# A change to a kernel

A Trainium2 kernel in Tile for eight cores. Each change is traced through the code before it is run; then its result is given, and at the end why.

## The inputs

From the reference program:

~~~python
D_MODEL = 1024
BATCH = 1
SEQ = 2048
DEPTH = 1
N_MIXERS = 2
N_LRU = (DEPTH + N_MIXERS - 1) // N_MIXERS
N_SSD = DEPTH // N_MIXERS
CONV_W = 4
EPS = 1e-6
LRU_WIDTH = D_MODEL
LRU_HEADS = 8
LRU_BLOCK = LRU_WIDTH // LRU_HEADS
LRU_C = 8.0
SSD_D_INNER = 2 * D_MODEL
SSD_HEAD_DIM = 64
SSD_HEADS = SSD_D_INNER // SSD_HEAD_DIM
SSD_GROUPS = 4
SSD_HPG = SSD_HEADS // SSD_GROUPS
SSD_STATE = 128
SSD_CHUNK = 128
SSD_CONV_DIM = SSD_D_INNER + 2 * SSD_GROUPS * SSD_STATE
SSD_IN_DIM = SSD_D_INNER + SSD_CONV_DIM + SSD_HEADS
N_EXPERTS = 16
N_EXPERT_GROUPS = 4
EXPERTS_PER_GROUP = N_EXPERTS // N_EXPERT_GROUPS
TOP_K = 2
D_EXPERT = D_MODEL // 4
kernel_name = "hybrid_rglru_ssd_grouped_moe_adaln"
~~~

The reference program's inputs, by name, type and shape, before any split over the cores:

~~~text
x: bfloat16 [1, 2048, 1024]
c: bfloat16 [1, 1024]
ada_w: bfloat16 [1, 1024, 6144]
ada_b: bfloat16 [1, 6144]
norm1_g: bfloat16 [1, 1024]
norm2_g: bfloat16 [1, 1024]
lru_w_in: bfloat16 [1, 1024, 2048]
lru_conv_w: bfloat16 [1, 4, 1024]
lru_conv_b: bfloat16 [1, 1024]
lru_wa: bfloat16 [1, 8, 128, 128]
lru_ba: bfloat16 [1, 1024]
lru_wx: bfloat16 [1, 8, 128, 128]
lru_bx: bfloat16 [1, 1024]
lru_lambda: bfloat16 [1, 1024]
lru_w_out: bfloat16 [1, 1024, 1024]
ssd_w_in: bfloat16 [0, 1024, 5152]
ssd_conv_w: bfloat16 [0, 4, 3072]
ssd_conv_b: bfloat16 [0, 3072]
ssd_dt_bias: bfloat16 [0, 32]
ssd_a_log: bfloat16 [0, 32]
ssd_d: bfloat16 [0, 32]
ssd_norm_g: bfloat16 [0, 2048]
ssd_w_out: bfloat16 [0, 2048, 1024]
router_w: bfloat16 [1024, 16]
router_b: bfloat16 [16]
moe_w_gate: bfloat16 [1, 16, 1024, 256]
moe_w_up: bfloat16 [1, 16, 1024, 256]
moe_w_down: bfloat16 [1, 16, 256, 1024]
final_norm_g: bfloat16 [1024]
~~~

## The kernel

This version passes the check below. Parts that the changes do not touch are left out, as marked.

~~~python
import math
import concourse.bass as bass
from concourse import mybir
BF = mybir.dt.bfloat16
F32 = mybir.dt.float32
I32 = mybir.dt.int32
AF = mybir.ActivationFunctionType
OP = mybir.AluOpType
AX = mybir.AxisListType
EIGHT = ("core_a", "core_b", "hbm")
GROUPS = [list(range(8))]
EPS = 1e-6
TILES = (6, 14)
BATCHES = ((3,), (2, 2, 2, 1))
def input_shard_spec():
    return {
        "lru_conv_w": (None, None, EIGHT),
        "lru_conv_b": (None, EIGHT),
        "lru_wa": (None, EIGHT, None, None),
        "lru_ba": (None, EIGHT),
        "lru_wx": (None, EIGHT, None, None),
        "lru_bx": (None, EIGHT),
        "lru_lambda": (None, EIGHT),
    }
def kernel(tc, ins, outs):
    nc = tc.nc
    out = outs[0]
    pid = nc.partition_id()
    eid = pid // 2
    half = pid % 2
    V, S, G, T = nc.vector, nc.scalar, nc.gpsimd, nc.tensor
    ET = mybir.EngineType
    with (
        tc.sbuf_pool(name="const", bufs=1) as cp,
        tc.sbuf_pool(name="wts", bufs=1) as wp,
        tc.sbuf_pool(name="big", bufs=1) as bp,
        tc.sbuf_pool(name="small", bufs=2) as sp,
        tc.tile_pool(name="dr", bufs=1, space=bass.MemoryType.DRAM) as dp,
        tc.psum_pool(name="ps", bufs=4) as pp,
        tc.psum_pool(name="pa", bufs=2) as ap_,
        tc.psum_pool(name="pt", bufs=2) as tp,
        tc.manual_schedule(engines={ET.PE, ET.Activation, ET.DVE, ET.Pool, ET.SP}),
    ):
        def bank(name):
            return pp.tile([128, 512], F32, name=name, tag="bank")
        def abank(name):
            return ap_.tile([128, 512], F32, name=name, tag="acc")
        def tbank(name):
            return tp.tile([128, 8, 128], BF, name=name, tag="tbank")
        def gate(dst, src):
            V.tensor_copy(dst, src)
        x = ins["x"][0]
        adaw = ins["ada_w"][0].rearrange("(p k) n -> p k n", p=128)
        v = nc.vector
        mx_pool = tc.sbuf_pool(name="mx", bufs=1)
        mp = mx_pool.__enter__()
        xt = []
        xv = x.rearrange("(h s r i) n -> h s r i n", h=2, s=2, r=8)
        ct = cp.tile([128, 8], BF, name="ct")
        def load_x(h):
            t = bp.tile([128, 1024], BF, name=f"x{h}")
            for s in range(2):
                nc.sync.dma_start(out=t[s * 64 : s * 64 + 64, :], in_=xv[h, s, bass.ds(pid, 1)].rearrange("o i n -> (o i) n"))
            xt.append(t)
        S.preload_act_table_set("natural_log_exp_and_others")
        rowsA = cp.tile([16, 128], BF, name="rowsA")
        rowsB = cp.tile([8, 128], BF, name="rowsB")
        warm = cp.tile([128, 1], F32, name="warm")
        V.memset(warm[:], 0.0)
        ones = cp.tile([128, 128], BF, name="ones")
        V.memset(ones[:], 1.0)
        mhalf = cp.tile([128, 1], F32, name="mhalf")
        V.memset(mhalf[:], -0.5)
        epst = cp.tile([128, 1], F32, name="epst")
        V.memset(epst[:], EPS)
        lnh = cp.tile([128, 1], F32, name="lnh")
        V.memset(lnh[:], math.log(0.5))
        identf = cp.tile([128, 128], F32, name="identf")
        G.memset(identf[:], 1.0)
        G.affine_select(out=identf[:], in_=identf[:], compare_op=OP.is_equal, fill=0.0, base=0, pattern=[[-1, 128]], channel_multiplier=1)
        ident = cp.tile([128, 128], BF, name="ident")
        V.tensor_copy(ident[:], identf[:])
        load_x(0)
        S.dma_start(out=ct[:], in_=ins["c"][0].rearrange("(p k) -> p k", p=128))
        adabA = cp.tile([1, 256], BF, name="adabA")
        S.dma_start(out=adabA[:], in_=ins["ada_b"][:, bass.ds(pid * 256, 256)])
        S.activation(warm[:], warm[:], AF.Exp)
        S.dma_start(out=rowsA[0:8, :], in_=ins["norm1_g"][0].rearrange("(k p) -> k p", p=128))
        S.dma_start(out=rowsA[8:16, :], in_=ins["norm2_g"][0].rearrange("(k p) -> k p", p=128))
        adaA = mp.tile([128, 8, 256], BF, name="adaA", tag="ada")
        nc.sync.dma_start(out=adaA[:], in_=adaw[:, :, bass.ds(pid * 256, 256)])
        load_x(1)
        win = mp.tile([128, 8, 2, 128], BF, name="win", tag="win")
        winv = ins["lru_w_in"][0].rearrange("(k p) (t f) -> p k t f", p=128, t=2)
        for t in (1, 0):
            nc.sync.dma_start(out=win[:, :, t, :], in_=winv[:, :, t, bass.ds(pid * 128, 128)])
        for n, nm in ((0, "lru_conv_w"), (4, "lru_conv_b"), (5, "lru_ba"), (6, "lru_bx"), (7, "lru_lambda")):
            src = ins[nm][0] if n == 0 else ins[nm][:, :]
            (G if n in (4, 5, 6) else nc.sync).dma_start(out=rowsB[n : n + src.shape[0], :], in_=src)
        wax = mp.tile([128, 2, 128], BF, name="wax")
        goff = pid * 256 + 2048 + eid // 2 * 2048
        adab = cp.tile([1, 256], BF, name="adab")
        adabB = cp.tile([1, 256], BF, name="adabB")
        rb = cp.tile([1, 16], BF, name="rb")
        rw = cp.tile([128, 8, 16], BF, name="rw")
        def late_loads():
            nc.sync.dma_start(out=wax[:, 0, :], in_=ins["lru_wa"][0, 0])
            nc.sync.dma_start(out=wax[:, 1, :], in_=ins["lru_wx"][0, 0])
            nc.sync.dma_start(out=adab[:], in_=ins["ada_b"][:, bass.ds(goff, 256)])
            nc.sync.dma_start(out=adabB[:], in_=ins["ada_b"][:, bass.ds(pid * 256 + 3072, 256)])
            nc.sync.dma_start(out=rb[:], in_=ins["router_b"].rearrange("(o e) -> o e", o=1))
            nc.sync.dma_start(out=rw[:], in_=ins["router_w"].rearrange("(k p) e -> p k e", p=128))
        def rstd_from(ss, name):
            ms = sp.tile([128, 1], F32, name=f"ms_{name}", tag="ms")
            V.tensor_scalar(ms[:], ss, 1.0 / 1024, EPS, OP.mult, OP.add)
            r = sp.tile([128, 1], F32, name=f"r_{name}", tag="rstd")
            G.tensor_tensor(r[:], ms[:], mhalf[:], OP.pow)
            return r
        hA = [bp.tile([128, 2, 4096], BF, name=f"hA{h}", tag=f"H{h}") for h in range(2)]
        modA = cp.tile([128, 8, 2], F32, name="modA")
        modB = cp.tile([128, 8, 2], F32, name="modB")
        g12 = cp.tile([128, 2, 1024], BF, name="g12")
        Vall = cp.tile([128, 8, 16], BF, name="Vall")
        yr = [bp.tile([128, 8, 128], BF, name=f"yr{h}") for h in range(2)]
        x1d = dp.tile([2048, 1024], BF, name="x1d")
        meta = cp.tile([128, 16, 10], BF, name="meta")
        def send_in(cc, sems, o, i, **kw):
            r = sems.pop(0)
            inc = cc.remote_dma_broadcast_einops(o, i, remote_sem=r, **kw)
            cc.wait_inc(r, inc, acquire=[o])
        def coll(stream, o, i, **kw):
            send_in(rcc, rsems, o, i, **kw)
        cneg = cp.tile([128, 8], F32, name="cneg")
        cond = cp.tile([128, 8], BF, name="cond")
        S.activation(cneg[:], ct[:], AF.Exp, scale=-1.0)
        V.tensor_scalar(cneg[:], cneg[:], 1.0, None, OP.add)
        V.reciprocal(cneg[:], cneg[:])
        V.tensor_tensor(cond[:], cneg[:], ct[:], OP.mult)
        def mod_cols(w, brow, name):
            mps = bank(f"modp{name}")
            for n in range(2):
                for k in range(8):
                    T.matmul(mps[:, n : n + 1], lhsT=w[:, k, n * 128 : n * 128 + 128], rhs=cond[:, k : k + 1], start=(k == 0), stop=False)
                T.matmul(mps[:, n : n + 1], lhsT=brow[0:1, n * 128 : n * 128 + 128], rhs=ones[0:1, 0:1], start=False, stop=True)
            own = cp.tile([128, 2], F32, name=f"mod_own{name}")
            V.tensor_copy(own[:], mps[:, 0:2])
            return own
        def normed(h):
            junk = sp.tile([128, 1024], BF, name="junk", tag="junk", bufs=1)
            ss = sp.tile([128, 1], F32, name="ss", tag="ss")
            S.activation(junk[:], xt[h][:], AF.Square, accum_out=ss[:])
            r = rstd_from(ss[:], f"n1{h}")
            xn = sp.tile([128, 1024], BF, name="xn", tag="xn")
            V.tensor_scalar(xn[:], xt[h][:], r[:], None, OP.mult)
            return xn
        hn = []
        with tc.collective(replica_groups=GROUPS, shared_outs=[hA[0][:], hA[1][:], modA[:]], sems=5, stream="a") as cc:
            sems = list(cc.sems)
            def gather_x(h, xn, between=None):
                pt = tbank(f"pt{h}")
                for k in range(8):
                    T.transpose(pt[:, k, :], xn[:, k * 128 : (k + 1) * 128], ident[:])
                own = mp.tile([128, 2, 8, 64], BF, name=f"own{h}")
                for q in range(2):
                    V.tensor_copy(own[:, q], pt[:, :, q * 64 : q * 64 + 64])
                    send_in(cc, sems, hA[h][:, q].rearrange("p (r f) -> p r f", r=8), own[:, q].rearrange("p k t -> p (k t)"), repeat="R p f -> S p R f")
                    if between is not None and q == 0:
                        between()
                    hn.append(hA[h][:, q].rearrange("p (r k t) -> p r k t", r=8, k=8))
            xTt = []
            def flip_x(h):
                pt = pp.tile([128, 8, 128], BF, name=f"xT{h}", tag="bank")
                for k in range(8):
                    T.transpose(pt[:, k, :], xt[h][:, k * 128 : (k + 1) * 128], ident[:])
                t = mp.tile([128, 8, 128], BF, name=f"xTt{h}")
                S.copy(t[:], pt[:])
                xTt.append(t)
            xn0 = normed(0)
            flip_x(0)
            def send_mod():
                mA = mod_cols(adaA, adabA, "A")
                send_in(cc, sems, modA[:], mA[:], repeat="R p f -> S p R f")
            gather_x(0, xn0, send_mod)
            late_loads()
            xn1 = normed(1)
            flip_x(1)
            for _ in range(2):
                wp_ = bank("wp_")
                T.matmul(wp_[:], lhsT=win[:, 0, 1, :], rhs=win[:, 0:4, 1, :], start=True, stop=True)
            gather_x(1, xn1)
        mid = tc.collective(replica_groups=GROUPS, shared_outs=[g12[:], modB[:], Vall[:], yr[0][:], yr[1][:], x1d[:, :], meta[:]], sems=11, stream="r")
        rcc = mid.__enter__()
        rsems = list(rcc.sems)
        iota = cp.tile([128, 128], I32, name="iota")
        G.iota(iota[:], pattern=[[1, 128]], base=0, channel_multiplier=0)
        pidx = cp.tile([128, 1], I32, name="pidx")
        G.iota(pidx[:], pattern=[[1, 1]], base=0, channel_multiplier=1)
        qi = cp.tile([128, 16], I32, name="qi")
        G.iota(qi[:], pattern=[[1024, 2], [64, 8]], base=0, channel_multiplier=0)
        thi = cp.tile([128, 8, 4, 17], I32, name="thi")
        G.iota(thi[:], pattern=[[0, 8], [0, 4], [128, 17]], base=0, channel_multiplier=0)
        trif = cp.tile([128, 128], F32, name="trif")
        G.memset(trif[:], 1.0)
        G.affine_select(out=trif[:], in_=trif[:], compare_op=OP.is_ge, fill=0.0, base=0, pattern=[[1, 128]], channel_multiplier=-1)
        ltg = cp.tile([128, 4, 4], F32, name="ltg")
        G.memset(ltg[:], 1.0)
        G.affine_select(out=ltg[:], in_=ltg[:], compare_op=OP.is_gt, fill=0.0, base=0, pattern=[[1, 4], [-1, 4]], channel_multiplier=0)
        condr = mp.tile([128, 8, 128], BF, name="condr")
        G.tensor_copy(condr[:], cond[:, :, None].to_broadcast([128, 8, 128]))
        thr = cp.tile([128, 8, 4, 17], F32, name="thr")
        G.tensor_copy(thr[:], thi[:])
        G.affine_select(out=thr[:, 0:4], in_=thr[:, 0:4], compare_op=OP.is_gt, fill=1e9, base=0, pattern=[[1, 4], [-1, 4], [0, 17]], channel_multiplier=0)
        G.affine_select(out=thr[:, 4:8], in_=thr[:, 4:8], compare_op=OP.is_equal, fill=1e9, base=0, pattern=[[1, 4], [-1, 4], [0, 17]], channel_multiplier=0)
# ... lines 214 to 219 left out
        cols = cp.tile([128, 24], F32, name="cols")
# ... lines 221 to 223 left out
        a1 = cp.tile([128, 8], F32, name="a1")
        V.scalar_tensor_tensor(a1[:], shsc[:, 8:16], 1.0, cols[:, 0:8], OP.add, OP.mult)
        b1 = cp.tile([128, 8], BF, name="b1")
        V.tensor_copy(b1[:], shsc[:, 0:8])
        wins = mp.tile([128, 8, 2, 128], BF, name="wins")
        binc = cp.tile([128, 2], F32, name="binc")
        def scaled_in(t):
            for k in range(8):
                V.tensor_scalar(wins[:, k, t], win[:, k, t], a1[:, k : k + 1], None, OP.mult)
            bps = bank("bps")
            for k in range(8):
                T.matmul(bps[:, 0:1], lhsT=win[:, k, t, :], rhs=b1[:, k : k + 1], start=(k == 0), stop=(k == 7))
            V.tensor_copy(binc[:, t : t + 1], bps[:, 0:1])
        scaled_in(1)
        hba = cp.tile([128, 2], F32, name="hba")
        V.tensor_scalar(hba[:], cols[:, 21:23], 0.5, None, OP.mult)
        lam = cols[:, 23:24]
        ab = cp.tile([128, 1], F32, name="ab")
        S.activation(ab[:], lam, AF.Abs)
        ex = cp.tile([128, 1], F32, name="ex")
        S.activation(ex[:], ab[:], AF.Exp, scale=-1.0)
        lnv = cp.tile([128, 1], F32, name="lnv")
        S.activation(lnv[:], ex[:], AF.Ln, bias=1.0)
        mx = cp.tile([128, 1], F32, name="mx")
        V.tensor_scalar(mx[:], lam, -1.0, 0.0, OP.mult, OP.max)
        c1 = cp.tile([128, 1], F32, name="c1")
        V.tensor_scalar(c1[:], lnv[:], mx[:], -4.0, OP.add, OP.mult)
        c1b = cp.tile([128, 1], F32, name="c1b")
        V.tensor_scalar(c1b[:], c1[:], -2.0**-22, None, OP.add)
        diag = mp.tile([128, 4, 128], BF, name="diag")
        for k in range(4):
            V.tensor_scalar(diag[:, k, :], ident[:], cols[:, 16 + k : 17 + k], None, OP.mult)
        xbr = mp.tile([128, 3 + 2048], BF, name="xbr")
        V.memset(xbr[:, 0:3], 0.0)
        yT = [mp.tile([128, 8, 2, 64], BF, name=f"yT{h}") for h in range(2)]
# ... lines 259 to 261 left out
        def inproj(s, t):
            if t:
                p = tp.tile([128, 512], F32, name="px", tag="tbank")
            else:
                p = pgs[s] = bank("pg")
            for k in range(8):
                T.matmul(p[:], lhsT=wins[:, k, t, :], rhs=hn[s][:, :, k, :], start=(k == 0), stop=(k == 7))
            if t:
                pxs[s] = p
        def pre(s):
            c0 = 3 + s * 512
            V.tensor_scalar(xbr[:, c0 : c0 + 512], pxs[s][:], binc[:, 1:2], None, OP.add)
        def gelu(s):
            gel[s] = mp.tile([128, 512], BF, name="gel", bufs=4)
            S.activation(gel[s][:], pgs[s][:], AF.Gelu_apprx_tanh, bias=binc[:, 0:1])
        def conv(s):
            c0 = s * 512
            pc = bank("pc")
            for k in range(4):
                T.matmul(pc[:], lhsT=diag[:, k, :], rhs=xbr[:, c0 + k : c0 + k + 512], start=(k == 0), stop=(k == 3))
            pcs[s] = pc
        def biased(s):
            pc = pcs[s]
            xbs[s] = mp.tile([128, 512], BF, name="xb", bufs=2)
            V.tensor_scalar(xbs[s][:], pc[:], cols[:, 20:21], None, OP.add)
        def gates(s):
            pr, pi = abank("pr"), abank("pi")
            T.matmul(pr[:], lhsT=wax[:, 0, :], rhs=xbs[s][:], start=True, stop=True)
            T.matmul(pi[:], lhsT=wax[:, 1, :], rhs=xbs[s][:], start=True, stop=True)
            prs[s] = (pr, pi)
        def tanhs(s):
            pr, pi = prs[s]
            trs[s] = mp.tile([128, 512], F32, name="tr", bufs=2)
            ti = mp.tile([128, 512], BF, name="ti", bufs=2)
            S.activation(trs[s][:], pr[:], AF.Tanh, scale=0.5, bias=hba[:, 0:1])
            S.activation(ti[:], pi[:], AF.Tanh, scale=0.5, bias=hba[:, 1:2])
            tis[s] = ti
        def gated(s):
            ti = tis[s]
            ixs[s] = mp.tile([128, 512], BF, name="ix", bufs=2)
            V.scalar_tensor_tensor(ixs[s][:], ti[:], 1.0, xbs[s][:], OP.add, OP.mult)
        def decay(s):
            avs[s] = mp.tile([128, 512], F32, name="av", bufs=2)
            S.activation(avs[s][:], trs[s][:], AF.Exp, scale=c1[:], bias=c1b[:])
        def squared(s):
            ws[s] = mp.tile([128, 512], F32, name="w", bufs=2)
            V.scalar_tensor_tensor(ws[s][:], avs[s][:], 1.0 - 2.0**-23, avs[s][:], OP.min, OP.mult)
        def sqrt(s):
            S.activation(ws[s][:], ws[s][:], AF.Ln, scale=-1.0, bias=1.0)
            sqs[s] = mp.tile([128, 512], BF, name="sq", bufs=2)
            S.activation(sqs[s][:], ws[s][:], AF.Exp, scale=0.5, bias=lnh[:])
        hss = {}
        def bv(s):
            b = mp.tile([128, 512], BF, name="bv", bufs=2)
            V.tensor_tensor(b[:], ixs[s][:], sqs[s][:], OP.mult)
            return b
        def scan(s, b):
            hss[s] = mp.tile([128, 512], BF, name="hs", bufs=2)
            V.tensor_tensor_scan(hss[s][:], avs[s][:], b[:], 0.0 if s == 0 else hss[s - 1][:, 511:512], OP.mult, OP.add)
        def out_gate(s):
            V.tensor_tensor(yT[s // 2][:, :, s % 2, :], hss[s][:].rearrange("p (r t) -> p r t", r=8), gel[s][:].rearrange("p (r t) -> p r t", r=8), OP.mult)
        def recur(s):
            scan(s, bv(s))
            out_gate(s)
        def exchange(h):
            coll("y", yr[h][:], yT[h][:].rearrange("p r s t -> p r (s t)"), rearrange="R p S f -> S p R f")
        def table(name):
            S.preload_act_table_set(name)
        LNEXP, GELU, SILU = "natural_log_exp_and_others", "gelu_apprx_tanh_and_others", "silu_and_others"
# ... lines 331 to 333 left out
        adaG = mp.tile([128, 8, 256], BF, name="adaG", tag="ada")
        adaB = mp.tile([128, 8, 256], BF, name="adaB", tag="win")
        wown = mp.tile([128, 1024], BF, name="wown")
        wov = ins["lru_w_out"][0].rearrange("(k p) n -> p k n", p=128)
        wout = wp.tile([128, 8, 1024], BF, name="wout", tag="W")
        wgu = wp.tile([128, 4, 8, 512], BF, name="wgu")
        wd = wp.tile([128, 4, 2, 1024], BF, name="wd")
        fg = cp.tile([128, 1024], BF, name="fg")
        def load_out(q, src):
            gate(wout[0:1, q * 4, 0:1], src)
            nc.sync.dma_start(out=wout[:, q * 4 : q * 4 + 4], in_=wov[:, q * 4 : q * 4 + 4])
        def load_down(g, src):
            gate(wd[0:1, g, 0, 0:1], src)
            nc.sync.dma_start(out=wd[:, g], in_=ins["moe_w_down"][0, bass.ds(eid + 4 * g, 1)].rearrange("o (k p) d -> p (o k) d", p=128))
        def load_up(g, n, src):
            gate(wgu[0:1, g, 0, n * 256 : n * 256 + 1], src)
            nc.sync.dma_start(out=wgu[:, g, :, n * 256 : n * 256 + 256], in_=ins[("moe_w_gate", "moe_w_up")[n]][0, bass.ds(eid + 4 * g, 1)].rearrange("o (k p) f -> p (o k) f", p=128))
        def fold_g2(g, k, e=V):
            e.tensor_tensor(wd[:, g, k], wd[:, g, k], g12[:, 1, :], OP.mult)
        pre(0)
        first = xbr[0:1, 3:4]
        gate(adaG[0:1, 0, 0:1], first)
        nc.sync.dma_start(out=adaG[:], in_=adaw[:, :, bass.ds(goff, 256)])
        gate(adaB[0:1, 0, 0:1], first)
        nc.sync.dma_start(out=adaB[:], in_=adaw[:, :, bass.ds(pid * 256 + 3072, 256)])
        gate(wown[0:1, 0:1], first)
        nc.sync.dma_start(out=wown[:], in_=ins["lru_w_out"][0, bass.ds(pid * 128, 128), :])
        load_out(0, first)
        load_out(1, first)
        inproj(0, 0)
        gelu(0)
# ... lines 365 to 378 left out
        iotaf = cp.tile([128, 128], F32, name="iotaf")
        V.tensor_copy(iotaf[:], iota[:])
        iotab = cp.tile([128, 128], BF, name="iotab")
        V.tensor_copy(iotab[:], iota[:])
        tri = cp.tile([128, 128], BF, name="tri")
        V.tensor_copy(tri[:], trif[:])
        lt = cp.tile([128, 4, 4, 4], F32, name="lt")
        V.tensor_copy(lt[:], ltg[:, None, :, :].to_broadcast([128, 4, 4, 4]))
        tki_ = cp.tile([128, 2], I32, name="tki_")
        V.tensor_single_scalar(tki_[:, 0:1], pidx[:], 63, OP.bitwise_and)
        V.tensor_single_scalar(tki_[:, 1:2], pidx[:], 6, OP.logical_shift_right)
        tkf = cp.tile([128, 2], F32, name="tkf")
        V.tensor_copy(tkf[:], tki_[:])
        V.tensor_scalar(tkf[:, 1:2], tkf[:, 1:2], 512.0, None, OP.mult)
        tokB = cp.tile([128, 16], F32, name="tokB")
        V.tensor_copy(tokB[:], qi[:])
        V.tensor_scalar(tokB[:], tokB[:], tkf[:, 1:2], None, OP.add)
        p31i = cp.tile([128, 1], I32, name="p31i")
        V.tensor_single_scalar(p31i[:], pidx[:], 31, OP.bitwise_and)
        p31 = cp.tile([128, 1], F32, name="p31")
        V.tensor_copy(p31[:], p31i[:])
        selz = cp.tile([128, 224], BF, name="selz")
        V.memset(selz[:], 0.0)
        V.tensor_scalar(selz[:, 96:128], iotaf[:, 0:32], p31[:], None, OP.is_equal)
        rst0 = cp.tile([128, 4, 16], F32, name="rst0")
        V.memset(rst0[:], 1.0)
        V.memset(rst0[:, :, 0:1], 0.0)
        rst1 = cp.tile([128, 4, 8], F32, name="rst1")
        V.tensor_copy(rst1[:], rst0[:, :, 0:8])
        trim = cp.tile([128, 128], BF, name="trim")
# ... lines 409 to 414 left out
        for k in range(8):
            T.matmul(gps[:, 0:256], lhsT=condr[:, k, :], rhs=adaG[:, k, :], start=(k == 0), stop=False)
        T.matmul(gps[:, 0:256], lhsT=ones[0:1, :], rhs=adab[0:1, :], start=False, stop=True)
        decay(0)
        decay(1)
        squared(0)
        g12o = cp.tile([128, 256], BF, name="g12o")
        V.tensor_copy(g12o[:], gps[:, 0:256])
        coll("m", g12[:].rearrange("p g (r f) -> p (g r) f", r=4), g12o[:], repeat="R p f -> S p R f")
        squared(1)
        load_down(1, avs[0][0:1, 0:1])
# ... lines 426 to 435 left out
        mB = mod_cols(adaB, adabB, "B")
        coll("m", modB[:], mB[:], repeat="R p f -> S p R f")
        load_down(2, mB[0:1, 0:1])
        wt = pp.tile([128, 8, 128], BF, name="wt", tag="bank")
# ... lines 440 to 451 left out
        woT = mp.tile([128, 8, 128], BF, name="woT")
# ... lines 453 to 457 left out
        a2 = cp.tile([128, 8], F32, name="a2")
        V.scalar_tensor_tensor(a2[:], shsc2[:, 8:16], 1.0, cols[:, 8:16], OP.add, OP.mult)
        b2 = cp.tile([128, 8], F32, name="b2")
        V.tensor_copy(b2[:], shsc2[:, 0:8])
        def halves(f, hl):
            V.tensor_copy(hl[:, :, 0, :], f[:])
            V.tensor_tensor(hl[:, :, 1, :], f[:], hl[:, :, 0, :], OP.subtract)
        rwf = cp.tile([128, 8, 16], F32, name="rwf")
        V.tensor_tensor(rwf[:], rw[:], a2[:, :, None].to_broadcast([128, 8, 16]), OP.mult)
        rwbf = mp.tile([128, 8, 16], F32, name="rwbf")
# ... lines 468 to 471 left out
        rwg = cp.tile([128, 8, 16], BF, name="rwg")
        V.tensor_tensor(rwg[:], rwf[:], g1p[:, 0:8, None].to_broadcast([128, 8, 16]), OP.mult)
        gated(3)
        rwh = cp.tile([128, 8, 2, 16], BF, name="rwh")
        halves(rwf, rwh)
        rwb = mp.tile([128, 8, 2, 16], BF, name="rwb")
# ... lines 478 to 484 left out
        vown = cp.tile([128, 16], BF, name="vown")
        V.tensor_copy(vown[:], vps[:, 0:16])
        coll("m", Vall[:], vown[:], repeat="R p f -> S p R f")
        lbp = bank("lbp")
        T.matmul(lbp[:, 0:256], lhsT=ones[:], rhs=rwb[:].rearrange("p k a e -> p (k a e)"), start=True, stop=True)
# ... lines 490 to 499 left out
        lb = cp.tile([128, 16], F32, name="lb")
        V.tensor_reduce(lb[:], lbp[:, 0:272].rearrange("p (k e) -> p e k", e=16), AX.X, OP.add)
        for h in range(2):
            t = cp.tile([128, 16], F32, name=f"xl{h}")
# ... lines 504 to 510 left out
        def residual(h, n):
            if n == 0:
                x1bs[h] = bp.tile([128, 1024], BF, name=f"x1b{h}")
                ss2s[h] = sp.tile([128, 2], F32, name="ss2")
# ... lines 515 to 523 left out
        def add_residual(h, n):
            x1b, po = x1bs[h], pos_[h, n]
            c = slice(n * 512, n * 512 + 512)
            t1 = sp.tile([128, 512], F32, name="t1")
            V.tensor_tensor(t1[:], po[:], g12[:, 0, c], OP.mult)
            V.tensor_tensor(x1b[:, c], t1[:], xt[h][:, c], OP.add)
        def squares(h, n):
            c = slice(n * 512, n * 512 + 512)
            junk = sp.tile([128, 1024], BF, name="junk", tag="junk", bufs=1)
            S.activation(junk[:, c], x1bs[h][:, c], AF.Square, accum_out=ss2s[h][:, n : n + 1])
        def send_rows(h, q):
            coll("r", x1d[h * 1024 + q * 512 : h * 1024 + q * 512 + 512].rearrange("(r i) n -> r i n", r=8), x1bs[h][q * 64 : q * 64 + 64], repeat="R i n -> S R i n")
        mts = {}
        def route(h, fill=()):
            fill = list(fill)
            lp, ss2 = lps[h], ss2s[h]
            ss = sp.tile([128, 1], F32, name="ss", tag="ss")
            V.tensor_reduce(ss[:], ss2[:], AX.X, OP.add)
            r = sp.tile([128, 1], F32, name=f"r_n2{h}", tag="rstd")
            S.activation(r[:], ss[:], AF.Ln, scale=1.0 / 1024, bias=epst[:])
            S.activation(r[:], r[:], AF.Exp, scale=-0.5)
            lg = sp.tile([128, 16], F32, name="lg")
            V.tensor_tensor(lg[:], lp[:, 0:16], xl[h][:], OP.add)
            if fill:
                fold_g2(*fill.pop(0))
            yield 4
            V.scalar_tensor_tensor(lg[:], lg[:], r[:], lb[:], OP.mult, OP.add)
            yield
            nm = sp.tile([128, 1], F32, name="nm")
            V.tensor_reduce(nm[:], lg[:], AX.X, OP.max, negate=True)
            e = sp.tile([128, 4, 4], F32, name="e")
            S.activation(e[:].rearrange("p g e -> p (g e)"), lg[:], AF.Exp, bias=nm[:])
            if fill:
                fold_g2(*fill.pop(0))
            yield 3
            shp = [128, 4, 4, 4]
            gt = sp.tile(shp, F32, name="gt4")
            ge = sp.tile(shp, F32, name="ge4")
# ... lines 562 to 564 left out
            mt = mts[h] = sp.tile([128, 10], BF, name="mt")
# ... lines 566 to 572 left out
            rk = sp.tile([128, 4, 4], F32, name="rk4")
            V.tensor_reduce(rk[:], gt[:], AX.X, OP.add)
            yield
            top = sp.tile([128, 4, 4], F32, name="top")
            V.scalar_tensor_tensor(top[:], rk[:], 1.5, e[:], OP.is_lt, OP.mult)
            yield
            gs = sp.tile([128, 4], F32, name="gs")
            V.tensor_reduce(gs[:], top[:], AX.X, OP.add)
            yield
            gm = sp.tile([128, 1], F32, name="gm")
            V.tensor_reduce(gm[:], gs[:], AX.X, OP.max)
            yield
            eq = sp.tile([128, 4], F32, name="eq")
# ... lines 586 to 588 left out
            cum = sp.tile([128, 4], F32, name="cum")
            V.tensor_tensor_scan(cum[:], ones[:, 0:4], eq[:], 0.0, OP.mult, OP.add)
            yield
            ohf = sp.tile([128, 4], F32, name="ohf")
# ... lines 593 to 597 left out
            g4 = sp.tile([128, 4], F32, name="g4")
            V.tensor_reduce(g4[:], top[:].rearrange("p g e -> p e g"), AX.X, OP.add)
            yield
            V.tensor_scalar(mt[:, 4:8], g4[:], gm[:], None, OP.mult)
            coll("r", meta[:, h * 8 : h * 8 + 8], mt[:], repeat="R p f -> S p R f")
            yield
        def run(*gens):
            todo = [[g, 0] for g in gens]
            while todo:
                for it in list(todo):
                    if it[1]:
                        it[1] -= 1
                        continue
                    r = next(it[0], "end")
                    if r == "end":
                        todo.remove(it)
                    elif isinstance(r, int):
                        it[1] = r
        def chain(*gens):
            for g in gens:
                yield from g
        def folds(*gk):
            for g, k in gk:
                yield 4
                fold_g2(g, k)
# ... lines 623 to 640 left out
        def second_half():
            scan(3, bv3)
            yield
            out_gate(3)
            exchange(1)
            send_rows(0, 0)
            yield
# ... lines 648 to 659 left out
        gate(fg[0:1, 0:1], x1bs[1][0:1, 0:1])
        nc.sync.dma_start(out=fg[:], in_=ins["final_norm_g"].rearrange("(o n) -> o n", o=1).to_broadcast([128, 1024]))
        def rest_of_second():
            yield 3
            add_residual(1, 1)
            squares(1, 1)
            yield 5
            yield from route(1)
        mx_pool.__exit__(None, None, None)
        with tc.sbuf_pool(name="moe", bufs=1) as kp:
            rA = bp.tile([128, 8, 1024], BF, name="rA", tag="H0")
            rB = kp.tile([128, 2, 1024], BF, name="rB")
            recv = [rA[:, j] for j in range(8)] + [rB[:, j] for j in range(2)]
            ogA = bp.tile([128, 8, 1024], BF, name="ogA", tag="H1")
            ogB = wp.tile([128, 8, 1024], BF, name="ogB", tag="W")
            ogC = kp.tile([128, 4, 1024], BF, name="ogC")
            ogs = [[ogA[:, 0:6]], [ogB[:, 0:4], ogB[:, 4:8], ogC[:], ogA[:, 6:8]]]
            tkd = [dp.tile([128, n], I32, name=f"tkd{i}") for i, n in enumerate(TILES)]
            left = cp.tile([128, 16, 4], BF, name="left")
            def sort(ps):
                NT, Q = TILES[ps], (8, 16)[ps]
                NJ = NT // 2
# ... lines 682 to 684 left out
                W = 4 * Q
# ... lines 686 to 690 left out
                inc = kp.tile([128, 4, Q], F32, name=f"inc{ps}")
# ... lines 692 to 694 left out
                cmp = kp.tile([128, R, 4, I1 - I0], F32, name=f"cmp{ps}")
                V.tensor_tensor(cmp[:], inc[:, None, :, Q - 1 : Q].to_broadcast([128, R, 4, I1 - I0]), thr[:, 0:R, :, I0:I1], (OP.is_ge, OP.is_gt)[ps])
                yield
                base = kp.tile([128, R], F32, name=f"base{ps}")
                V.tensor_reduce(base[:], cmp[:].rearrange("p r g i -> p r (g i)"), AX.X, OP.add)
                yield
                rank_ = kp.tile([128, 4, Q], F32, name=f"rank{ps}")
                V.tensor_tensor(rank_[:], cmt, inc[:], OP.add)
                yield
                pm = kp.tile([128, 4, Q], F32, name=f"pm{ps}")
                V.scalar_tensor_tensor(pm[:], base[:, 0:4, None].to_broadcast([128, 4, Q]), 128.0, rank_[:], OP.mult, OP.add)
                yield
                if ps == 0:
                    lim = kp.tile([128, 4], F32, name="lim")
                    lim2 = kp.tile([128, 4], F32, name="lim2")
# ... lines 710 to 712 left out
                    ok = kp.tile([128, 4, Q], F32, name="ok")
                    V.tensor_tensor(ok[:], rank_[:], lim2[:, :, None].to_broadcast([128, 4, Q]), OP.is_le)
                    yield
                    V.tensor_tensor(ok[:], ok[:], oh, OP.mult)
                    yield
                    V.tensor_tensor(pm[:], pm[:], ok[:], OP.mult)
                    yield
                else:
                    V.tensor_tensor(pm[:], pm[:], oh, OP.mult)
                    yield
                pos = kp.tile([128, Q], F32, name=f"pos{ps}")
                V.tensor_reduce(pos[:], pm[:].rearrange("p g q -> p q g"), AX.X, OP.add)
                yield
                posi = kp.tile([128, Q], I32, name=f"posi{ps}")
                V.tensor_scalar(posi[:], pos[:], -1.0, None, OP.add)
                yield
                hl = kp.tile([128, 2, Q], I32, name=f"hl{ps}")
                V.tensor_single_scalar(hl[:, 1], posi[:], 127, OP.bitwise_and)
                yield
                V.tensor_single_scalar(hl[:, 0], posi[:], 7, OP.logical_shift_right)
                yield
                hlb = kp.tile([128, 2, Q], BF, name=f"hlb{ps}")
                V.tensor_copy(hlb[:], hl[:])
                yield
                ahot = kp.tile([128, Q, NT], BF, name=f"ahot{ps}")
                V.tensor_tensor(ahot[:], iotab[:, None, 0:NT].to_broadcast([128, Q, NT]), hlb[:, 0, :, None].to_broadcast([128, Q, NT]), OP.is_equal)
                yield
                val = kp.tile([128, Q, 6], BF, name=f"val{ps}")
                G.tensor_copy(val[:, :, 0:1], m[:, :, bass.ds(4 + eid, 1)])
                G.tensor_copy(val[:, :, 1], tkf[:, 0:1].to_broadcast([128, Q]))
                G.tensor_copy(val[:, :, 2], tokB[:, 0:Q])
                G.tensor_copy(val[:, :, 3:5], m[:, :, 8:10])
                G.memset(val[:, :, 5:6], -4096.0)
                rr = kp.tile([128, Q, NT, 6], BF, name=f"rr{ps}")
                G.tensor_tensor(rr[:], ahot[:, :, :, None].to_broadcast([128, Q, NT, 6]), val[:, :, None, :].to_broadcast([128, Q, NT, 6]), OP.mult)
                bhot = kp.tile([128, Q, 128], BF, name=f"bhot{ps}")
                V.tensor_tensor(bhot[:], iotab[:, None, :].to_broadcast([128, Q, 128]), hlb[:, 1, :, None].to_broadcast([128, Q, 128]), OP.is_equal)
                yield
                yield "srt"
                srt = bank("srt")
                for q in range(Q):
                    T.matmul(srt[:, 0 : NT * 6], lhsT=bhot[:, q, :], rhs=rr[:, q].rearrange("p t v -> p (t v)"), start=(q == 0), stop=(q == Q - 1))
                sv = kp.tile([128, NT, 6], F32, name=f"sv{ps}")
                V.tensor_copy(sv[:].rearrange("p t v -> p (t v)"), srt[:, 0 : NT * 6])
                yield
                me = kp.tile([128, NJ, 6], F32, name=f"me{ps}")
                V.tensor_copy(me[:], sv[:].rearrange("p (j h) v -> p h j v", h=2)[:, bass.ds(half, 1), :, :].rearrange("p o j v -> p (o j) v"))
                yield
                tki = kp.tile([128, NJ], I32, name=f"tki{ps}")
                V.tensor_tensor(tki[:], me[:, :, 1], me[:, :, 2], OP.add)
                yield
                rs = kp.tile([128, NJ], F32, name=f"rs{ps}")
                V.tensor_tensor(rs[:], me[:, :, 3], me[:, :, 4], OP.add)
                yield
                mine = iotab[0:1, 0:NT].rearrange("p (j h) -> p h j", h=2)[:, bass.ds(half, 1), :].rearrange("p o j -> p j o")
                cmg = kp.tile([1, NJ, 3], F32, name=f"cmg{ps}")
                V.tensor_tensor(cmg[:], mine.to_broadcast([1, NJ, 3]), base[0:1, None, 1:4].to_broadcast([1, NJ, 3]), OP.is_ge)
                yield
                nsf = kp.tile([1, NJ], F32, name=f"nsf{ps}")
                V.tensor_reduce(nsf[:], cmg[:], AX.X, OP.add)
                yield
                ns = kp.tile([1, NJ], I32, name=f"ns{ps}")
                V.tensor_copy(ns[:], nsf[:])
                yield
                d = ds[ps] = dict(me=me, tki=tki, rs=rs, ns=ns, sv=sv, x1=x1d[0:1024, :] if ps == 0 else x1d[:, :])
                if ps == 0:
                    d["rest"] = (oh, ok)
            def leftover(d):
                oh, ok = d["rest"]
                V.tensor_tensor(left[:, 0:8].rearrange("p q g -> p g q"), oh, ok[:], OP.subtract)
            def final_index(ps):
                d, NT = ds[ps], TILES[ps]
                tg = kp.tile([128, NT], F32, name=f"tg{ps}")
                V.tensor_reduce(tg[:], d["sv"][:, :, 1:3], AX.X, OP.add)
                tgi = kp.tile([128, NT], I32, name=f"tgi{ps}")
                V.tensor_copy(tgi[:], tg[:])
                nc.sync.dma_start(out=tkd[ps][:], in_=tgi[:])
                d["ts"] = kp.tile([128, NT], I32, name=f"ts{ps}")
                V.scalar_tensor_tensor(d["ts"][:], d["sv"][:, :, 5], 4096.0, tg[:], OP.add, OP.add)
                d["xs"] = []
                t0 = 0
                for b, nr in enumerate(BATCHES[ps]):
                    n = 32 * nr
                    to = kp.tile([128, 1], I32, name=f"to{ps}{b}")
                    nc.sync.dma_start(out=to[0:n], in_=tkd[ps][bass.ds(pid * 16, 16), t0 : t0 + 2 * nr].rearrange("a t -> t a"))
                    t0 += 2 * nr
                    d["xs"].append((n, to))
            def final_rows(ps):
                d = ds[ps]
                for b, (n, to) in enumerate(d["xs"]):
                    t = kp.tile([128, 1024], BF, name=f"xs{ps}{b}")
                    G.indirect_dma_start(out=t[0:n], out_offset=None, in_=d["x1"], in_offset=bass.IndirectOffsetOnAxis(ap=to[0:n], axis=0))
                    d["xs"][b] = t
            todo = [(ps, j) for ps in range(2) for j in range(TILES[ps] // 2)]
            N = len(todo)
            ds, xg, xns, hTs, pts, ats, acts, regs, pgus = {}, {}, {}, {}, {}, {}, {}, {}, {}
            def fetch(i):
                ps, j = todo[i]
                d = ds[ps]
                xg[i] = kp.tile([128, 1024], BF, name="xg", bufs=4)
                G.indirect_dma_start(out=xg[i][:], out_offset=None, in_=d["x1"], in_offset=bass.IndirectOffsetOnAxis(ap=d["tki"][:, j : j + 1], axis=0))
            def norm(i):
                ps, j = todo[i]
                xns[i] = kp.tile([128, 1024], BF, name="xn2", bufs=2)
                V.tensor_scalar(xns[i][:], xg[i][:], ds[ps]["rs"][:, j : j + 1], None, OP.mult)
            def flip(i):
                pts[i] = [tbank("ptv"), tbank("pts")]
                for k in range(8):
                    T.transpose(pts[i][k % 2][:, k // 2, :], xns[i][:, k * 128 : (k + 1) * 128], ident[:])
            def modulate(i):
                hTs[i] = [kp.tile([128, 4, 128], BF, name=f"hT{u}", bufs=2) for u in range(2)]
                for k in range(8):
                    if k % 2 == 0:
                        V.tensor_scalar(hTs[i][0][:, k // 2, :], pts[i][0][:, k // 2, :], a2[:, k : k + 1], b2[:, k : k + 1], OP.mult, OP.add)
                    else:
                        S.activation(hTs[i][1][:, k // 2, :], pts[i][1][:, k // 2, :], AF.Identity, bias=b2[:, k : k + 1], scale=a2[:, k : k + 1])
            def group_of(i):
                ps, j = todo[i]
                regs[i] = T.value_load(ds[ps]["ns"][0:1, j : j + 1], min_val=0, max_val=3)
            def expert(i):
                pgus[i] = bank("pgu")
                for k in range(8):
                    T.matmul(pgus[i][:], lhsT=hTs[i][k % 2][:, k // 2, :], rhs=wgu[:, bass.ds(regs[i], 1), k, :].rearrange("p o f -> p (o f)"), start=(k == 0), stop=(k == 7))
            def swish(i):
                sl = kp.tile([128, 256], BF, name="sl", bufs=2)
                S.activation(sl[:], pgus[i][:, 0:256], AF.Silu)
                return sl
            def glu(i, sl):
                ps, j = todo[i]
                acts[i] = kp.tile([128, 256], BF, name="act", bufs=2)
                V.scalar_tensor_tensor(acts[i][:], sl[:], ds[ps]["me"][:, j, 0:1], pgus[i][:, 256:512], OP.mult, OP.mult)
            def flip_act(i):
                at = pp.tile([128, 8, 128], BF, name="at", tag="bank")
                for k in range(2):
                    T.transpose(at[:, k, :], acts[i][:, k * 128 : (k + 1) * 128], ident[:])
                ats[i] = kp.tile([128, 2, 128], BF, name="aT", bufs=2)
                V.tensor_copy(ats[i][:], at[:, 0:2, :])
            def down(i):
                po = [bank("pd0"), bank("pd1")]
                for m in range(2):
                    for k in range(2):
                        T.matmul(po[m][:], lhsT=ats[i][:, k, :], rhs=wd[:, bass.ds(regs[i], 1), k, m * 512 : m * 512 + 512].rearrange("p o f -> p (o f)"), start=(k == 0), stop=(k == 1))
                return po
            def give(i, po):
                part = kp.tile([128, 1024], BF, name="part", bufs=2)
                V.tensor_copy(part[:, 0:512], po[0][:])
                S.copy(part[:, 512:1024], po[1][:])
                send_in(cc, sems, recv[i], part[:], rearrange="R (S a) f -> S (R a) f")
            def batch_of(i):
                ps, j = todo[i]
                b = 0
                while j >= BATCHES[ps][b]:
                    j -= BATCHES[ps][b]
                    b += 1
                return ps, b, j
            def collect(i):
                ps, b, jj = batch_of(i)
                n = 32 * BATCHES[ps][b]
                last = jj == BATCHES[ps][b] - 1
                d = ds[ps]
                if jj == 0:
                    d["acc"] = [abank(f"acc{m}") for m in range(2)]
                acc = d["acc"]
                for m in range(2):
                    c = slice(m * 512, m * 512 + 512)
                    if jj == 0:
                        T.matmul(acc[m][0:n], lhsT=ident[0:n, 0:n], rhs=d["xs"][b][0:n, c], start=True, stop=False)
                    T.matmul(acc[m][0:n], lhsT=selz[:, 96 - 32 * jj : 96 - 32 * jj + n], rhs=recv[i][:, c], start=False, stop=last)
                return (ps, b, n, acc) if last else None
            def squares2(ps, b, n, acc):
                ss2 = sp.tile([128, 2], F32, name="ss2")
                for m in range(2):
                    junk = sp.tile([128, 1024], BF, name="junk", tag="junk", bufs=1)
                    S.activation(junk[0:n, m * 512 : m * 512 + 512], acc[m][0:n], AF.Square, accum_out=ss2[0:n, m : m + 1])
                return ss2
            def finish(ps, b, n, acc, ss2, tail):
                ss = sp.tile([128, 1], F32, name="ss", tag="ss")
                V.tensor_tensor(ss[0:n], ss2[0:n, 0:1], ss2[0:n, 1:2], OP.add)
                r = sp.tile([128, 1], F32, name="rf", tag="rstd")
                if tail:
                    S.activation(r[0:n], ss[0:n], AF.Ln, scale=1.0 / 1024, bias=epst[0:n])
                    S.activation(r[0:n], r[0:n], AF.Exp, scale=-0.5)
                    return r
                V.tensor_scalar(ss[0:n], ss[0:n], 1.0 / 1024, EPS, OP.mult, OP.add)
                G.tensor_tensor(r[0:n], ss[0:n], mhalf[0:n], OP.pow)
                return r
            def emit(ps, b, n, acc, r):
                o = kp.tile([128, 1024], BF, name="o", bufs=2)
                for m in range(2):
                    c = slice(m * 512, m * 512 + 512)
                    V.scalar_tensor_tensor(o[0:n, c], acc[m][0:n], r[0:n], fg[0:n, c], OP.mult, OP.mult)
                send_in(cc, sems, ogs[ps][b], o[0:n].rearrange_multi_partition("(t a) f -> t a f", a=16), repeat="R t a f -> S (R a) t f")
            def scatter(ps, b):
                t0 = 2 * sum(BATCHES[ps][:b])
                for t in range(2 * BATCHES[ps][b]):
                    i = G.indirect_dma_start(out=out[0], out_offset=bass.IndirectOffsetOnAxis(ap=ds[ps]["ts"][:, t0 + t : t0 + t + 1], axis=0), in_=ogs[ps][b][:, t, :], in_offset=None, oob_is_err=False)
                    tc.declare_no_dep(i.ins, group="out", reason="disjoint rows")
                    tc.add_to_no_dep_group("out", i.ins)
            def until(g, label):
                while next(g, label) != label:
                    pass
            def first_tokens():
                yield from sort(0)
                for i in range(3):
                    fetch(i)
            run(first_tokens(), rest_of_second())
            for q in range(2):
                send_rows(1, q)
            mid.__exit__(None, None, None)
            S.preload_act_table_set("silu_and_others")
            leftover(ds[0])
            for _ in range(9):
                wp_ = bank("wp_")
                T.matmul(wp_[:], lhsT=ident[:], rhs=wd[:, 3, 1, 0:512], start=True, stop=True)
            norm(0)
            flip(0)
            norm(1)
            modulate(0)
            flip(1)
            final_index(0)
            with tc.collective(replica_groups=GROUPS, shared_outs=[rA[:], rB[:], ogA[:], ogB[:], ogC[:]], sems=N + 5, stream="ret") as cc:
                sems = list(cc.sems)
                done, scat, sends = None, [], []
                def warm_pe(n, src):
                    for _ in range(n):
                        wp_ = bank("wp_")
                        T.matmul(wp_[:], lhsT=ident[:], rhs=src, start=True, stop=True)
                second = sort(1)
                for i in range(N + 2):
                    if done is not None:
                        emit(*done)
                        scat.append((i + 2, done[0], done[1]))
                        done = None
                    if i < N:
                        group_of(i)
                        expert(i)
                        if i == 0:
                            modulate(1)
                            V.tensor_copy(left[:, 8:16], meta[:, 8:16, 0:4])
                            until(second, "cps")
                            for _ in range(6):
                                next(second)
                        sl = swish(i)
                    if i == N - 1:
                        table(LNEXP)
                    if i == 2:
                        norm(3)
                    if 1 <= i <= N:
                        flip_act(i - 1)
                    if 1 <= i and i + 1 < N:
                        flip(i + 1)
                        modulate(i + 1)
                    if i < N:
                        if i == 1:
                            until(second, "srt")
                        glu(i, sl)
                    fin = collect(i - 2) if 2 <= i < N else None
                    ss2 = squares2(*fin) if fin else None
                    if 1 <= i <= N:
                        po = down(i - 1)
                        give(i - 1, po)
                    if i >= N:
                        fin = collect(i - 2)
                        ss2 = squares2(*fin) if fin else None
                    if i == 0:
                        norm(2)
                        for _ in range(6):
                            next(second)
                    elif i == 1:
                        until(second, "end")
                        fetch(3)
                        fetch(4)
                        final_index(1)
                    elif i + 2 < N:
                        norm(i + 2)
                    if fin:
                        done = (*fin, finish(*fin, ss2, i >= N))
                    if i >= 2 and i + 3 < N:
                        fetch(i + 3)
                    if i == 0:
                        final_rows(0)
                    if i == 3:
                        final_rows(1)
                    while scat and (scat[0][0] <= i):
                        scatter(*scat.pop(0)[1:])
                emit(*done)
                scat.append((0, done[0], done[1]))
                for _, ps, b in scat:
                    scatter(ps, b)
~~~

## The check

Each version is built for the chip and then run in the instruction-level simulator with its race detector on. The run must end, and the outputs must be finite and agree with the reference within bounds. A version can fail by a data race, a semaphore race, a deadlock, NaN or inf, wrong values, a read of memory that it has not written, or a refusal by the build. The simulator fills memory that was never written with NaN and refuses most reads of bytes that still belong to an earlier tile. Tile gives a tile its slot at its first write; tiles of one tag take their slots in the order in which the code first writes them, while other ready work may be reordered; a deadlock over slots is found when the kernel is built. The race detector takes semaphore waits and drains, with what follows from them, as order. Queue order serves between TensorE's matmuls and transposes, except in the row-tile case below; on another engine it does not order a compute instruction's write after an earlier compute instruction's read, whatever the distance. It also counts as data races, when nothing orders them, two engines on one PSUM bank and 32-partition quadrant, reads included; two matmuls from different row tiles of one tiling mode into one bank and quadrant; and two Pool instructions in which different Q7 cores both read or both write the same 16 partitions, the cores being counted from each operand's start partition. A wait on an engine's compute instruction covers its earlier compute instructions. Most reads of SBUF or PSUM bytes last written under another tensor's name are refused, padding included.

## Change 1, to the kernel above

~~~diff
--- before.py
+++ after.py
@@ -1,5 +1,6 @@
 import math
 import concourse.bass as bass
+from concourse.libnrt import PhysicalAddress, get_dma_mask_from_physical, logical_to_physical_core_id
 from concourse import mybir
 BF = mybir.dt.bfloat16
 F32 = mybir.dt.float32
@@ -896,18 +897,38 @@
                 V.tensor_scalar(ss[0:n], ss[0:n], 1.0 / 1024, EPS, OP.mult, OP.add)
                 G.tensor_tensor(r[0:n], ss[0:n], mhalf[0:n], OP.pow)
                 return r
+            def to_first(sem, og, o, nt):
+                for arm in tc.SwitchCoreId([ET.Pool], n=128):
+                    me = arm.logical % 8
+                    first = arm.logical - me
+                    masks = [get_dma_mask_from_physical(logical_to_physical_core_id(first + r), logical_to_physical_core_id(first)) for r in range(8)]
+                    to = PhysicalAddress.from_phys(logical_to_physical_core_id(first), node_id=0)
+                    for t in range(nt):
+                        cc.remote_dma(
+                            og[me * 16 : me * 16 + 16, t, :],
+                            o[t * 16 : t * 16 + 16, :],
+                            remote_sem=sem,
+                            pid=to.pnc,
+                            routing_id=to.rid,
+                            dma_engine_mask=masks[me],
+                        )
+                    if me == 0:
+                        cc.wait_inc(sem, nt * sum(m.bit_count() for m in masks), acquire=[og])
             def emit(ps, b, n, acc, r):
                 o = kp.tile([128, 1024], BF, name="o", bufs=2)
                 for m in range(2):
                     c = slice(m * 512, m * 512 + 512)
                     V.scalar_tensor_tensor(o[0:n, c], acc[m][0:n], r[0:n], fg[0:n, c], OP.mult, OP.mult)
-                send_in(cc, sems, ogs[ps][b], o[0:n].rearrange_multi_partition("(t a) f -> t a f", a=16), repeat="R t a f -> S (R a) t f")
+                to_first(sems.pop(0), ogs[ps][b], o, n // 16)
             def scatter(ps, b):
                 t0 = 2 * sum(BATCHES[ps][:b])
-                for t in range(2 * BATCHES[ps][b]):
-                    i = G.indirect_dma_start(out=out[0], out_offset=bass.IndirectOffsetOnAxis(ap=ds[ps]["ts"][:, t0 + t : t0 + t + 1], axis=0), in_=ogs[ps][b][:, t, :], in_offset=None, oob_is_err=False)
-                    tc.declare_no_dep(i.ins, group="out", reason="disjoint rows")
-                    tc.add_to_no_dep_group("out", i.ins)
+                for arm in tc.SwitchCoreId([ET.Pool], n=128):
+                    if arm.logical % 8:
+                        continue
+                    for t in range(2 * BATCHES[ps][b]):
+                        i = G.indirect_dma_start(out=out[0], out_offset=bass.IndirectOffsetOnAxis(ap=ds[ps]["ts"][:, t0 + t : t0 + t + 1], axis=0), in_=ogs[ps][b][:, t, :], in_offset=None, oob_is_err=False)
+                        tc.declare_no_dep(i.ins, group="out", reason="disjoint rows")
+                        tc.add_to_no_dep_group("out", i.ins)
             def until(g, label):
                 while next(g, label) != label:
                     pass
~~~

### Trace

1. The hunks, in order.
 - Import hunk: adds `PhysicalAddress`, `get_dma_mask_from_physical` and `logical_to_physical_core_id`. No buffer is touched.
 - New `to_first(sem, og, o, nt)`: a switch over 128 core ids on Pool. Each arm issues `nt` calls of `cc.remote_dma` from rows of `o` into `og` of one core, with increments on `sem`. Only arms with `me == 0` hold `cc.wait_inc`.
 - `emit`: the broadcast `send_in` becomes `to_first(sems.pop(0), ogs[ps][b], o, n // 16)`.
 - `scatter`: the indirect DMAs into `out[0]` move into a Pool switch, and arms with `arm.logical % 8` nonzero skip them.

 No pool tag, PSUM bank or tile shape changes.

2. Addresses. The old send was `"R t a f -> S (R a) t f"` with `a=16`: sender R's row `t*16 + a` went to partition `R*16 + a`, slot `t`, on every receiver. The new one writes `og[me * 16 : me * 16 + 16, t, :]` from `o[t * 16 : t * 16 + 16, :]`.
 - First trip, ps 0, b 0: n = 96, nt = 6. Core 0 sends `o[0:16]` to `og[0:16, 0]`, then up to `o[80:96]` to `og[0:16, 5]`.
 - Core 7 writes `og[112:128, 0..5]`.
 - `og` is `ogA[:, 0:6]`, so t = 5 is in range.
 - Middle, ps 1, b 1: n = 64, nt = 4, `og` is `ogB[:, 4:8]`, t runs 0 to 3.
 - Last, ps 1, b 3: n = 32, nt = 2, `og` is `ogA[:, 6:8]`, t = 0, 1.

 Each side is 16 partitions by 1024 bf16. The mapping equals the old one on the receiver, and the eight senders cover all 128 partitions. Both access patterns step partitions in dim 0 only, as the Trainium skill requires of SBUF-side DMA patterns.

3. Do the sent rows of `o` hold written bytes? `V.scalar_tensor_tensor(o[0:n, c], ...)` writes rows 0 to n over both halves of the columns, and the last row sent is `nt*16 - 1 = n - 1`. All are written before the send.

4. Does `o` get reused too early? Its tag has two slots. `emit` runs for five batches, so the third `emit` writes the slot of the first. The remote DMAs are ordinary traced reads of `o` in every arm, since every core id from 0 to 127 falls in an arm that sends. The DVE write into that slot therefore has a tracked reader to wait on. No hand-written wait of the old code is dropped here except the receive wait, which has moved.

5. Semaphore count. One sem is popped per `emit`. The pool has `sems=N + 5` with N = 3 + 7 = 10, thus 15. `give` pops 10 and the five batches pop 5, so the total still fits exactly. Each sem serves one batch only.
 - The receiver waits for `nt * sum(m.bit_count() for m in masks)`. The masks are built per sender r toward `first`, and each sender uses `masks[me]`. So sender r contributes `nt * bit_count(masks[r])` if each engine in a mask posts one increment per DMA.
 - This fits the Trainium skill's account of DMA completion, where each participating engine posts a +1 after its own data. Whether `remote_dma` with a mask posts exactly one per mask bit is not visible on the page.
 - The wait takes the whole total, so no partial value from one DMA can satisfy it in place of another. On cores 1 to 7 nothing increments that sem and nothing waits on it. No two waits compete for one value.

6. Can the new wait block for ever? Core 0's Pool queue now stops inside the switch until all eight cores have sent. Suppose ps 0's batch: `collect(2)` runs at i = 4, `done` is set there, and `emit` runs at the top of i = 5.
 - For core 7 to reach its `emit`, its `collect(0..2)` needs `recv[0..2]`, which core 0 supplies through `give(0..2)` at i = 1, 2, 3. Those are before core 0's `emit` in code order. `give(4)` comes later, at i = 5, and no sender's first emit needs it.
 - `fetch(7)` at i = 4 is also before the wait, and `fetch(8)` at i = 5 follows it.
 - The middle: ps 1, b 0 holds i = 3, 4, collected at i = 6 and emitted at i = 7; it needs `give(4)`, issued at i = 5.
 - The last batch is i = 9, collected at i = 11 and emitted after the loop; `give(9)` is issued at i = 10.

 Every transfer that the waited sends depend on precedes the wait on core 0, so no cycle forms.

7. Does core 0 read `og` only after arrival? `scatter` reads `ogs[ps][b][:, t, :]` on Pool in a later switch, with `scat.append((i + 2, ...))` delaying it or, at the end, directly after the last `emit`. The receiving arm's `cc.wait_inc(sem, ..., acquire=[og])` names `og`, on the same core that later scatters. The arms that scatter are `arm.logical % 8 == 0`, which is exactly the set where `me == 0`. Pool is in both switches, and the wait is an actual semaphore wait, not queue order. On other cores `og` is never read, so its unwritten state there is harmless.

8. Is core 0's `og` memory free when the remote writes land? `ogA` takes tag H1 after `hA[1]` and `ogB` takes tag W after `wout`. Both are still in `shared_outs` of the "ret" collective, unchanged, and the sends remain calls on that `cc`. What `remote_dma` takes from the collective's entry handshake is a builder matter not printed. The destination is a member of that group either way.

9. Scatter in the arms. For ps 0, t runs 0 to 5, `ts` column `t0 + t`; for ps 1, t0 is 0, 4, 8, 12. Indices are unchanged. The `declare_no_dep` group now covers writes in many arms, of which one runs. Rows of one DMA that are out of bounds are dropped by `oob_is_err=False` as before. The dump of ps 0 and the rows of ps 1 remain disjoint.

10. Does the result still exist? Earlier each core scattered all 2048 rows into its own `outs[0]`. Now only core 0 does; cores 1 to 7 write nothing to `out`. If the check reads `out` of every core, those outputs are never written and hold NaN. If it reads the first core's copy, or one shared output, all rows are there. No printed line is an output shard spec; the check speaks of "the outputs" only. The full duplicate written by all eight cores shows the result is replicated, and the new helper's purpose rests on the first copy being what is taken. This stays the largest open point.

11. Build aspects. 128 arms times 20 remote DMAs over the five batches gives 2560 Pool instructions, plus 16 arms times 20 scatters, 320. Only one arm per switch runs. The destination is SBUF, the source is SBUF, and the dtype is bf16 on both sides, so no cast arises. Crossbar transposes, which the Trainium skill warns against next to remote writes, do not occur here: every transpose is TensorE's.

12. Weighing. Mapping, counts, wait and order close from the code. The riskiest new access is core 0's scatter read of `og`, closed by `cc.wait_inc(sem, nt * sum(m.bit_count() for m in masks), acquire=[og])` in the same core's arm. The remaining doubt is first whether unwritten outputs of cores 1 to 7 are compared (NaN), then the per-mask increment and a builder refusal of a wait or DMA in an arm. The forecast is a pass, with NaN as the next likeliest end.

Verdict before the run: it passes the check (chance of passing: 69 in 100).

### Result

The version passed the check.

## Why change 1 passed

A near version read memory that it had not written, or went out of bounds:

~~~text
concourse.bass_interp.WorkerFailure: Worker process crashed during simulation: 2 (exit code 1), 5 (exit code 1), 6 (exit code 1), 7 (exit code 1), 8 (exit code 1)
Worker 2 raised RuntimeError: Attempt to read data for sbuf tensor ogA_949 (id: 178) accessed memory that's potentially conflicting with
- hA1_176 (line 120, id: 27)
(The other workers' errors are in this exception's `raised`, and on stderr.)
~~~

From that version to this one:

~~~diff
--- before.py
+++ after.py
@@ -923,8 +923,11 @@
             def scatter(ps, b):
                 t0 = 2 * sum(BATCHES[ps][:b])
-                for t in range(2 * BATCHES[ps][b]):
-                    i = G.indirect_dma_start(out=out[0], out_offset=bass.IndirectOffsetOnAxis(ap=ds[ps]["ts"][:, t0 + t : t0 + t + 1], axis=0), in_=ogs[ps][b][:, t, :], in_offset=None, oob_is_err=False)
-                    tc.declare_no_dep(i.ins, group="out", reason="disjoint rows")
-                    tc.add_to_no_dep_group("out", i.ins)
+                for arm in tc.SwitchCoreId([ET.Pool], n=128):
+                    if arm.logical % 8:
+                        continue
+                    for t in range(2 * BATCHES[ps][b]):
+                        i = G.indirect_dma_start(out=out[0], out_offset=bass.IndirectOffsetOnAxis(ap=ds[ps]["ts"][:, t0 + t : t0 + t + 1], axis=0), in_=ogs[ps][b][:, t, :], in_offset=None, oob_is_err=False)
+                        tc.declare_no_dep(i.ins, group="out", reason="disjoint rows")
+                        tc.add_to_no_dep_group("out", i.ins)
             def until(g, label):
                 while next(g, label) != label:
~~~

The easiest place to break is the read in `scatter`. Core 0's `og` gets all 128 partitions from eight senders, `og[me * 16 : me * 16 + 16, t, :]`. Cores 1 to 7 now receive nothing, whereas the old broadcast filled every core. The line that keeps this right is `if arm.logical % 8: continue`: only the core with `me == 0` reads.

The near version kept `to_first` but ran the scatter loop on all cores. Its message shows this: reading `ogA_949` hit bytes "potentially conflicting with" `hA1_176`. `ogA` and `hA[1]` share tag `H1`, so a core that received no rows still holds `hA[1]` data there. Worker 2 was such a core: the repair takes the read away from cores 1 to 7 only, leaves core 0's reads as they were, and passed. The other workers' errors are not printed. The deciding rule, from the check and the message, is that most reads of bytes still belonging to an earlier tile are refused, this read of `ogA` among them.

On core 0 the order comes from `acquire=[og]`: `wait_inc` only declares the count, and the later reads of `og` are held until it is met. Each of the five batches has its own semaphore: 10 pops in `give` plus 5 equal `N + 5` = 15.

On a chip. No chip run of this version is shown, and a pass in the simulator leaves that open.

The trace in hindsight. The forecast was right. Step 7 decided it with "On other cores `og` is never read", though it called unwritten `og` merely harmless; the near run shows reading it is refused. Step 6 is false in "Core 0's Pool queue now stops inside the switch": `wait_inc` executes nothing, and the later scatter reads wait. Step 7's "the wait is an actual semaphore wait" is false for the same line. Step 5's "nothing increments that sem" on cores 1 to 7 is false: the join pads those arms up to the largest total. Its "nothing waits on it" is false too, since every announced count is waited for at the end of the kernel. The pass settles the doubts of steps 5, 10 and 12 in the simulator: the mask count is right, one core's output suffices, and the build accepts the arms. Step 10's "its own `outs[0]`" was a guess.

To carry over. When a broadcast becomes a send to one core, check that every later read of the destination is confined to that core, since elsewhere the slot still holds the earlier tile.
